# A change to a kernel

A Trainium2 kernel in Tile for eight cores. Each change is traced through the code before it is run; then its result is given, and at the end why.

## The inputs

From the reference program:

~~~python
D_MODEL = 2048
BATCH = 1
SEQ = 256
DEPTH = 2
HEAD_DIM = 128
Q_BLOCK = 128
NORM_EPS = 1e-6
FOX_HEADS = 8
FOX_W = FOX_HEADS * HEAD_DIM
DIFF_HEADS = 4
DIFF_V_DIM = 2 * HEAD_DIM
DIFF_QK_W = DIFF_HEADS * 2 * HEAD_DIM
DIFF_V_W = DIFF_HEADS * DIFF_V_DIM
MLA_HEADS = 8
MLA_Q_RANK = 512
MLA_KV_RANK = 512
MLA_NOPE = 128
MLA_ROPE = 64
MLA_V = 128
ROPE_THETA = 10000.0
MOBA_HEADS = 8
MOBA_W = MOBA_HEADS * HEAD_DIM
MOBA_BLOCK = 256
MOBA_TOPK = 3
MOBA_Q_CHUNK = 16
MEM_LEN = 256
XATTN_HEADS = 4
XATTN_DIM = 128
XATTN_W = XATTN_HEADS * XATTN_DIM
FFN_DIM = 4 * D_MODEL
AB_IN = 3 * FOX_W + FOX_HEADS + 2 * DIFF_QK_W + DIFF_V_W
AB_OUT = FOX_W + DIFF_V_W
CD_IN = MLA_Q_RANK + MLA_KV_RANK + MLA_ROPE + 3 * MOBA_W
CD_OUT = MLA_HEADS * MLA_V + MOBA_W
N_EVEN = (DEPTH + 1) // 2
N_ODD = DEPTH // 2
kernel_name = 'hybrid_fox_diff_mla_moba_trunk'
_drawn_inputs = setup_float32
def setup_float32(seed: int = 0) -> dict:
    key = jax.random.key(0)
    ks = jax.random.split(key, 20)
    nrm = lambda k, shp, sc: jax.random.normal(k, shp, jnp.float32) * sc
    gain = lambda k, shp: 1.0 + 0.02 * jax.random.normal(k, shp, jnp.float32)
    return {
        'x': nrm(ks[0], (BATCH, SEQ, D_MODEL), 1.0),
        'mem': nrm(ks[1], (BATCH, MEM_LEN, D_MODEL), 1.0),
        'mem_norm': gain(ks[2], (D_MODEL,)),
        'mem_wkv': nrm(ks[3], (D_MODEL, 2 * XATTN_W), D_MODEL ** -0.5),
        'norms': gain(ks[4], (DEPTH, 6, D_MODEL)),
        'xattn_wq': nrm(ks[5], (DEPTH, D_MODEL, XATTN_W), D_MODEL ** -0.5),
        'xattn_wo': nrm(ks[6], (DEPTH, XATTN_W, D_MODEL), XATTN_W ** -0.5),
        'ffn_w1': nrm(ks[7], (DEPTH, D_MODEL, FFN_DIM), D_MODEL ** -0.5),
        'ffn_w2': nrm(ks[8], (DEPTH, FFN_DIM, D_MODEL), FFN_DIM ** -0.5),
        'ab_w_in': nrm(ks[9], (N_EVEN, D_MODEL, AB_IN), D_MODEL ** -0.5),
        'ab_w_out': nrm(ks[10], (N_EVEN, AB_OUT, D_MODEL), AB_OUT ** -0.5),
        'fox_b_f': 2.0 + 0.1 * jax.random.normal(ks[11], (N_EVEN, FOX_HEADS), jnp.float32),
        'diff_lambda': nrm(ks[12], (N_EVEN, 4, HEAD_DIM), 0.1),
        'diff_subln': gain(ks[13], (N_EVEN, DIFF_V_DIM)),
        'cd_w_in': nrm(ks[14], (N_ODD, D_MODEL, CD_IN), D_MODEL ** -0.5),
        'cd_w_out': nrm(ks[15], (N_ODD, CD_OUT, D_MODEL), CD_OUT ** -0.5),
        'mla_q_norm': gain(ks[16], (N_ODD, MLA_Q_RANK)),
        'mla_kv_norm': gain(ks[17], (N_ODD, MLA_KV_RANK)),
        'mla_w_uq': nrm(ks[18], (N_ODD, MLA_Q_RANK, MLA_HEADS * (MLA_NOPE + MLA_ROPE)), MLA_Q_RANK ** -0.5),
        'mla_w_ukv': nrm(ks[19], (N_ODD, MLA_KV_RANK, MLA_HEADS * (MLA_NOPE + MLA_V)), MLA_KV_RANK ** -0.5),
    }
def setup_float32(seed=0):
    import zlib
    import numpy as np
    out = dict(_drawn_inputs(seed))
    spreads = {}
    factors = {'fox_b_f': 27.16, 'diff_subln': 4.027, 'mla_q_norm': 8.0, 'mla_kv_norm': 8.0}
    for name, (base, spread) in spreads.items():
        noise = np.random.default_rng([zlib.crc32(name.encode()), seed]).standard_normal(out[name].shape)
        drawn = base * np.exp(spread * noise) if base else spread * noise
        out[name] = __import__('jax').numpy.asarray(drawn.astype(out[name].dtype))
    for name, factor in factors.items():
        out[name] = (out[name] * factor).astype(out[name].dtype)
    return out
def setup_inputs():
    return {k: jnp.asarray(v).astype(jnp.bfloat16) for k, v in setup_float32(0).items()}
~~~

## The kernel

This version passes the check below. Parts that the changes do not touch are left out, as marked.

~~~python
import math
import ml_dtypes
import numpy as np
import concourse.bass as bass
from concourse import mybir
BF = mybir.dt.bfloat16
FH = mybir.dt.float16
F32 = mybir.dt.float32
ALU = mybir.AluOpType
AF = mybir.ActivationFunctionType
AX = mybir.AxisListType.X
EIGHT = ("core_a", "core_b", "hbm")
# ... lines 13 to 18 left out
CT = 128
NCH = 256 // CT
TS = CT // 8
# ... lines 22 to 28 left out
def _tables():
# ... lines 30 to 34 left out
    bias = np.zeros((8, 128, 768), np.float32)
# ... lines 36 to 50 left out
    eye = np.eye(128, dtype=np.float32)
    fold = np.tile(np.eye(64, dtype=np.float32), (2, 2))
# ... lines 53 to 56 left out
    rope = np.concatenate([cos, cos, -sin, sin], axis=0)
    tri = (np.arange(128)[:, None] <= np.arange(128)[None, :]).astype(np.float32)
    cf = np.concatenate([tri, rope], axis=1).astype(np.float32)
    return bias.reshape(1024, 768).astype(ml_dtypes.bfloat16), scal.reshape(1024, 32), cb, cf
def kernel(tc, ins, outs):
    nc = tc.nc
    V, S, G, T, D = nc.vector, nc.scalar, nc.gpsimd, nc.tensor, nc.sync
# ... lines 64 to 69 left out
    pid = D.partition_id()
    import contextlib
    with contextlib.ExitStack() as es:
# ... lines 73 to 75 left out
        kp = es.enter_context(tc.sbuf_pool(name="work", bufs=1))
        pp = es.enter_context(tc.psum_pool(name="psum", bufs=1))
        def mmps(shape, dtype=F32):
            return pp.tile(shape, dtype, name="mm", tag="mm", bufs=4)
        def chps(c, shape, dtype=F32):
# ... lines 81 to 88 stand in the diff
                    one.ins, chain[-depth].name,
                    mybir.DependencyInfo(mybir.DependencyClass.Sync, mybir.DependencyReason.DATA), reason="pace",
                )
            chain.append(one.ins)
        epsb = cp.tile([128, 1], F32, name="epsb")
# ... lines 94 to 98 left out
        D.dma_start(out=cb[:], in_=d_cb[:, :])
        ident, fold = cb[:, 0:128], cb[:, 128:256]
        def rows(name, src, tag):
            t = kp.tile([NCH * TS, 2048], BF, name=name, tag=tag)
            v = src.rearrange("(c q) d -> c q d", c=NCH)
# ... lines 104 to 114 stand in the diff
        c2048, c256, c512, ones = (consts[:, i, :] for i in range(4))
        onesf = cp.tile([128, 1], F32, name="onesf")
        V.memset(onesf[:], 1.0)
        identh = cp.tile([128, 128], FH, name="identh")
# ... lines 119 to 121 left out
        wqk = wp.tile([128, 16, 2, 256], BF, name="wqk0", tag="wa")
        wv = wp.tile([128, 16, 264], BF, name="wv0", tag="wb")
        for g in range(4):
            k = slice(4 * g, 4 * g + 4)
            wload(wqk[:, k, 0, :], wab[:, k, bass.ds(off, 256)])
            wload(wqk[:, k, 1, :], wab[:, k, bass.ds(off + 1024, 256)])
# ... lines 128 to 139 stand in the diff
        tb = cp.tile([128, 3, 256], BF, name="tb")
        D.dma_start(out=tb[:].rearrange("p a k -> p (a k)"), in_=d_bias[bass.ds(pid * 128, 128), :])
        sc = cp.tile([128, 32], F32, name="sc")
# ... lines 143 to 155 stand in the diff
            wxo.append(wp.tile([128, 4, 2048], BF, name=f"wxo{l}", tag="wy"))
            src = ins["xattn_wq"][l].rearrange("(j p) n -> p j n", p=128)
            for g in range(8):
                wload(wxq[l][:, 2 * g:2 * g + 2, :], src[:, 2 * g:2 * g + 2, :])
            for j in range(8):
                n = slice((j % 2) * 1024, (j % 2 + 1) * 1024)
                wload(wxo[l][:, j // 2, n], ins["xattn_wo"][l, (j // 2) * 128:(j // 2 + 1) * 128, n])
        def load_w1(l):
            t = wp.tile([128, 16, 1024], BF, name=f"w1_{l}", tag="w1")
            src = ins["ffn_w1"][l].rearrange("(j p) n -> p j n", p=128)
            for g in range(16):
                wload(t[:, g, :], src[:, g, :])
            w1.append(t)
        def load_w2(l):
            parts = [
                wp.tile([128, 4, 2048], BF, name=f"w2a{l}", tag=("wa", "wx")[l]),
                wp.tile([128, 2, 2048], BF, name=f"w2b{l}", tag="wb"),
                wp.tile([128, 2, 2048], BF, name=f"w2c{l}", tag="wc"),
            ]
            rows_ = [parts[0][:, k] for k in range(4)] + [t[:, k] for t in parts[1:] for k in range(2)]
            for g in range(16):
                n = slice((g % 2) * 1024, (g % 2 + 1) * 1024)
                wload(rows_[g // 2][:, n], ins["ffn_w2"][l, (g // 2) * 128:(g // 2 + 1) * 128, n])
            w2.append(rows_)
        gt = cp.tile([128, 218], BF, name="gt")
        def gains(i):
            p0 = mmps([128, 128], BF)
            T.transpose(p0[:], gr[i][:], ident)
            n = 128 if i == 0 else 90
            V.tensor_copy(gt[:, 128 * i:128 * i + n], p0[:, 0:n])
        def gcol(i):
            return gt[:, 16 * i:16 * i + 16].unsqueeze(2).to_broadcast([128, 16, TS])
        def rsq(dst, src, n, power=-0.5, bias=epsb):
            tmp = kp.tile([128, n], F32, name="lnt", tag=f"lnt{n}", bufs=2)
            S.activation(tmp[:], src, AF.Ln, bias=bias[:])
            S.activation(dst, tmp[:], AF.Exp, scale=power)
        def small(name, c, dtype=F32, bufs=1):
            return kp.tile([128, 16, TS], dtype, name=name, tag=f"{name}{c}", bufs=bufs)
# ... lines 194 to 205 stand in the diff
                st = t
            r = kp.tile([128, TS], F32, name="r", tag=f"r{c}", bufs=2)
            rsq(r[:], st[:], TS, bias=epsb if extra is None else zero)
            return r[:].unsqueeze(1).to_broadcast([128, 16, TS])
        H = [None] * NCH
        E4 = [None] * NCH
        def gained(c, gi):
            hg = small("hgh", c, FH)
            V.tensor_tensor(hg[:], H[c][:], gcol(gi), ALU.mult)
            return hg
# ... lines 216 to 236 stand in the diff
            H[c] = h
        count = [0] * NCH
        def exchange(c, dst, src, **pat):
            count[c] += 1
            with tc.collective(
                replica_groups=GROUPS, shared_outs=[dst], sems=1, stream=f"s{c}_{count[c] % 3}"
            ) as cc:
                inc = cc.remote_dma_broadcast_einops(dst, src, remote_sem=cc.sems[0], **pat)
                cc.wait_inc(cc.sems[0], inc, acquire=[dst])
        def send_u(c, u, tag="U"):
            t = kp.tile([128, 8, 16 * TS], FH, name="U", tag=f"{tag}{c}")
# ... lines 248 to 254 stand in the diff
            return t
        def project_out(c, w, X, nk, dtype=FH):
            yp = kp.tile([128, 8, 16, TS], dtype, name="yp", tag=f"yp{c}")
            for g in range(4):
# ... lines 259 to 266 stand in the diff
                else:
                    S.activation(dst, src, AF.Copy)
            R = kp.tile([128, 8, 16 * TS], dtype, name="R", tag=f"R{c}")
            exchange(c, R[:], yp[:].rearrange("p s j t -> p s (j t)"), rearrange="R P S F -> S P R F")
            return R
        def total(c, R):
# ... lines 273 to 304 stand in the diff
                for i, co in term:
# ... lines 306 to 375 stand in the diff
            for g in range(2):
# ... lines 377 to 388 stand in the diff
        gsub = cp.tile([128, 2], F32, name="gsub")
# ... lines 390 to 396 stand in the diff
            V.reduce_sum(ls[:], lt[:], axis=AX)
            le = cp.tile([128, 2], F32, name="le")
            S.activation(le[:], ls[:], AF.Exp)
            lam = cp.tile([128, 1], F32, name="lam")
            V.scalar_tensor_tensor(lam[:], le[:, 0:1], LAM_INIT, le[:, 1:2], ALU.add, ALU.subtract)
            V.scalar_tensor_tensor(
                coef[:].rearrange("p a b -> p (a b)"), sc[:, 8:12], lam[:], sc[:, 4:8], ALU.mult, ALU.add
# ... lines 404 to 417 stand in the diff
            az = kp.tile([CT, 8], F32, name="az", tag="az")
            V.scalar_tensor_tensor(az[:], z[:], -1.0, z[:], ALU.mult, ALU.max)
            ez = kp.tile([CT, 8], F32, name="ez", tag="ez")
# ... lines 421 to 425 left out
            V.scalar_tensor_tensor(lf[:], z[:], 0.0, lz[:], ALU.min, ALU.subtract)
            ll = kp.tile([CT, 2, 8], F32, name="ll", tag="ll")
            V.tensor_tensor(ll[:], sc[:CT, 12:28].rearrange("p (a b) -> p a b", a=2),
# ... lines 429 to 439 stand in the diff
                for i in range(2):
                    V.tensor_scalar(CUM[:, i, cs], cps[:, i, :], CUM[:, i, c * CT - 1:c * CT], None, ALU.add)
            nk = CT * (c + 1)
            bias = kp.tile([CT, 2, nk], F32, name="bias", tag=f"bias{c}")
            V.tensor_tensor(bias[:], CUM[:, :, 0:nk], tb[:CT, 0:1, 256 - nk:].to_broadcast([CT, 2, nk]), ALU.add)
            return bias
        def scores(c, parts, scales, bias):
            nk = CT * (c + 1)
# ... lines 448 to 455 stand in the diff
                for i in range(2):
                    V.scalar_tensor_tensor(sb[:, i, :], sp[:, i, :], scales[i], bias[:, i, :], ALU.mult, ALU.add)
            return sb
        def values(c, PT, v):
# ... lines 460 to 495 stand in the diff
            wload(wuq[:, :, 0:192], suq[:, :, bass.ds(pid * 192, 192)])
            wload(wuq[:, :, 192:224], suq[:, :, bass.ds(pid * 192 + 160, 32)])
# ... lines 498 to 505 stand in the diff
        KN = ap.tile([128, 256], FH, name="KN")
        QN = ap.tile([128, 2, 256], FH, name="QN")
        V1 = ap.tile([CT, NCH, 2, 128], FH, name="V1")
        gtf = cp.tile([128, 8], F32, name="gtf")
        wug = []
        def fold_gains():
            V.tensor_copy(gtf[:], gt[:, 208:216])
            t = wp.tile([128, 2, 4, 256], FH, name="wug", tag="wmk")
            wug.extend((t[:, 0], t[:, 1]))
# ... lines 515 to 579 stand in the diff
            sb = scores(c, [
# ... lines 581 to 647 stand in the diff
                for j in range(8):
                    T.transpose(px[:, j * 128:(j + 1) * 128], hb[:, 8 * g + j, :], ident)
                if g:
                    V.tensor_copy(tok[:, g * 1024:(g + 1) * 1024], px[:])
                else:
                    S.activation(tok[:, g * 1024:(g + 1) * 1024], px[:], AF.Copy)
# ... lines 654 to 656 stand in the diff
~~~

## The check

Each version is built for the chip and then run in the instruction-level simulator with its race detector on. The run must end, and the outputs must be finite and agree with the reference within bounds. A version can fail by a data race, a semaphore race, a deadlock, NaN or inf, wrong values, a read of memory that it has not written, or a refusal by the build. The simulator fills memory that was never written with NaN and refuses most reads of bytes that still belong to an earlier tile. Tile gives a tile its slot at its first write; tiles of one tag take their slots in the order in which the code first writes them, while other ready work may be reordered; a deadlock over slots is found when the kernel is built. The race detector takes semaphore waits and drains, with what follows from them, as order. Queue order serves between TensorE's matmuls and transposes, except in the row-tile case below; on another engine it does not order a compute instruction's write after an earlier compute instruction's read, whatever the distance. It also counts as data races, when nothing orders them, two engines on one PSUM bank and 32-partition quadrant, reads included; two matmuls from different row tiles of one tiling mode into one bank and quadrant; and two Pool instructions in which different Q7 cores both read or both write the same 16 partitions, the cores being counted from each operand's start partition. A wait on an engine's compute instruction covers its earlier compute instructions. Most reads of SBUF or PSUM bytes last written under another tensor's name are refused, padding included.

## Change 1, to the kernel above

~~~diff
--- before.py
+++ after.py
@@ -81,8 +81,37 @@
             return pp.tile(shape, dtype, name="ch", tag=f"ch{c}", bufs=2)
         def first_last(i, n):
             return dict(start=i == 0, stop=i == n - 1)
+        clock = [0.0]
+        def mm(o, lhsT, rhs, **flags):
+            n = math.prod(o.shape[1:])
+            clock[0] += max(0.027, n / 1950.0) * (4 if rhs.dtype == F32 else 1)
+            T.matmul(o, lhsT, rhs, **flags)
+        def chain_in(w):
+            return (0, clock[0] + w)
+        def bulk_in(w):
+            return (2, clock[0] + w)
+        done = set()
+        stage = [0] * (NCH + 1)
+        def interleave(threads):
+            state = [[(2, 0.0), n, t] for n, t in enumerate(threads)]
+            while state:
+                free = [x for x in state if not isinstance(x[0], str)]
+                for x in state:
+                    if isinstance(x[0], str) and x[0] in done:
+                        x[0] = (0, clock[0])
+                        free.append(x)
+                now = [x for x in free if x[0][1] <= clock[0]]
+                if now:
+                    x = min(now, key=lambda x: (x[0][0], stage[x[1]], x[1]))
+                else:
+                    x = min(free, key=lambda x: x[0][1])
+                    clock[0] = x[0][1]
+                try:
+                    x[0] = next(x[2])
+                except StopIteration:
+                    state.remove(x)
         chain = []
-        def wload(dst, src, depth=4):
+        def wload(dst, src, depth=3):
             one = D.dma_start(out=dst, in_=src)
             if len(chain) >= depth:
                 tc.add_manual_dep(
@@ -104,11 +133,17 @@
             for c in range(NCH):
                 D.dma_start(out=t[c * TS:(c + 1) * TS, :], in_=v[c, bass.ds(pid * TS, TS), :])
             return t
-        xr = rows("xr", ins["x"][0], "yp0")
+        xr = rows("xr", ins["x"][0], "R0")
+        memr = rows("memr", ins["mem"][0], "R1")
         gr = [kp.tile([128, 128], BF, name=f"gr{i}") for i in range(2)]
         nrows = ins["norms"].rearrange("l n (j p) -> (l n j) p", p=128)
         V.memset(gr[1][:], 0.0)
         D.dma_start(out=gr[0][:], in_=nrows[0:128, :])
+        D.dma_start(out=gr[1][0:64, :], in_=nrows[128:192, :])
+        D.dma_start(out=gr[1][64:80, :], in_=ins["mem_norm"].rearrange("(j p) -> j p", p=128))
+        D.dma_start(out=gr[1][80:84, :], in_=ins["mla_q_norm"].rearrange("a (j p) -> (a j) p", p=128))
+        D.dma_start(out=gr[1][84:88, :], in_=ins["mla_kv_norm"].rearrange("a (j p) -> (a j) p", p=128))
+        D.dma_start(out=gr[1][88:90, :], in_=ins["diff_subln"].rearrange("a (j p) -> (a j) p", p=128))
         consts = cp.tile([128, 4, 128], BF, name="consts")
         for i, v in enumerate((1 / 2048, 1 / 256, 1 / 512, 1.0)):
             V.memset(consts[:, i, :], v)
@@ -128,12 +163,6 @@
             wload(wv[:, k, 0:256], wab[:, k, bass.ds(off + 2048, 256)])
             if g == 0:
                 wload(wv[:, :, 256:264], wab[:, :, 3072:3080])
-                D.dma_start(out=gr[1][0:64, :], in_=nrows[128:192, :])
-                D.dma_start(out=gr[1][64:80, :], in_=ins["mem_norm"].rearrange("(j p) -> j p", p=128))
-                D.dma_start(out=gr[1][80:84, :], in_=ins["mla_q_norm"].rearrange("a (j p) -> (a j) p", p=128))
-                D.dma_start(out=gr[1][84:88, :], in_=ins["mla_kv_norm"].rearrange("a (j p) -> (a j) p", p=128))
-                D.dma_start(out=gr[1][88:90, :], in_=ins["diff_subln"].rearrange("a (j p) -> (a j) p", p=128))
-        memr = rows("memr", ins["mem"][0], "yp1")
         cf = cp.tile([128, 384], F32, name="cf")
         D.dma_start(out=cf[:], in_=d_cf[:, :])
         tri, rope = cf[:, 0:128], cf[:, 128:384]
@@ -143,13 +172,18 @@
         D.dma_start(out=sc[:], in_=d_scal[bass.ds(pid * 128, 128), :])
         bfb = cp.tile([128, 8], BF, name="bfb")
         D.dma_start(out=bfb[:], in_=ins["fox_b_f"][0:1, :].to_broadcast([128, 8]))
-        lamt = kp.tile([128, 512], BF, name="lamt", tag="sb")
+        lamt = kp.tile([128, 512], BF, name="lamt", tag="sb0")
         D.dma_start(out=lamt[:], in_=ins["diff_lambda"].rearrange("a f d -> a (f d)").to_broadcast([128, 512]))
         wo0 = wp.tile([128, 2, 2048], BF, name="wo0", tag="wout")
-        for j in range(2):
-            wload(wo0[:, j], ins["ab_w_out"][0, j * 128:(j + 1) * 128, :])
         wmk = wp.tile([128, 16, 128], BF, name="wmk")
-        wload(wmk[:], ins["mem_wkv"].rearrange("(j p) n -> p j n", p=128))
+        for g in range(4):
+            k = slice(4 * g, 4 * g + 4)
+            wload(wmk[:, k], ins["mem_wkv"].rearrange("(j p) n -> p j n", p=128)[:, k])
+        def load_wo(t, rows_):
+            for j in range(2):
+                for n in (slice(0, 1024), slice(1024, 2048)):
+                    wload(t[:, j, n], rows_(j)[:, n])
+        load_wo(wo0, lambda j: ins["ab_w_out"][0, j * 128:(j + 1) * 128, :])
         wxq, wxo, w1, w2 = [], [], [], []
         def load_x(l):
             wxq.append(wp.tile([128, 16, 512], BF, name=f"wxq{l}", tag=("wx", "wa")[l]))
@@ -194,12 +228,13 @@
         def meansq(c, src):
             sq = small("sq", c, BF)
             S.activation(sq[:], src, AF.Square)
+            yield chain_in(0.45)
             st = chps(c, [128, TS])
             for j in range(16):
-                T.matmul(st[:], c2048, sq[:, j, :], **first_last(j, 16))
+                mm(st[:], c2048, sq[:, j, :], **first_last(j, 16))
             return st
         def rinv(c, src, extra=None):
-            st = meansq(c, src)
+            st = yield from meansq(c, src)
             if extra is not None:
                 t = kp.tile([128, TS], F32, name="msx", tag=f"msx{c}")
                 V.tensor_tensor(t[:], st[:], extra[:], ALU.add)
@@ -216,21 +251,21 @@
         def norm(c, src, gi):
             hg = small("hg", c)
             V.tensor_tensor(hg[:], src, gcol(gi), ALU.mult)
-            r = rinv(c, src)
+            r = yield from rinv(c, src)
             u = small("u", c, FH, bufs=2)
             V.tensor_tensor(u[:], hg[:], r, ALU.mult)
             return u
         def eps_unscaled(c):
-            st = meansq(c, H[c][:])
+            st = yield from meansq(c, H[c][:])
             ms = kp.tile([128, TS], F32, name="ms", tag=f"ms{c}")
             V.tensor_scalar(ms[:], st[:], EPS, None, ALU.add)
             e4 = kp.tile([128, TS], F32, name="e4", tag=f"e4{c}")
             V.scalar_tensor_tensor(e4[:], ms[:], EPS, ms[:], ALU.mult, ALU.mult)
             return e4
         def update(c, y, gi, extra=None):
-            r = rinv(c, y, extra)
             yg = small("yg", c)
             V.tensor_tensor(yg[:], y, gcol(gi), ALU.mult)
+            r = yield from rinv(c, y, extra)
             V.tensor_tensor(yg[:], yg[:], r, ALU.mult)
             h = small("h", c, bufs=2)
             V.tensor_tensor(h[:], H[c][:], yg[:], ALU.add)
@@ -248,7 +283,7 @@
             exchange(c, t[:], u[:].rearrange("p j t -> p (j t)"), repeat="R p f -> S p R f")
             return t[:].rearrange("p r (j t) -> p j r t", t=TS)
         def contiguous(c, U):
-            t = kp.tile([128, 16, CT], FH, name="Uc", tag="Uc")
+            t = kp.tile([128, 16, CT], FH, name="Uc", tag=f"yp{c}")
             for g in range(4):
                 k = slice(4 * g, 4 * g + 4)
                 V.tensor_copy(t[:, k, :].rearrange("p j (r t) -> p j r t", t=TS), U[:, k])
@@ -259,8 +294,10 @@
                 y = mmps([128, 4, CT])
                 for j in range(4):
                     for k in range(nk):
-                        T.matmul(y[:, j, :], w[k][:, (4 * g + j) * 128:(4 * g + j + 1) * 128], X[:, k, :],
+                        mm(y[:, j, :], w[k][:, (4 * g + j) * 128:(4 * g + j + 1) * 128], X[:, k, :],
                                  **first_last(j * nk + k, 4 * nk))
+                    if nk == 8 or j == 3:
+                        yield bulk_in(0)
                 dst, src = yp[:, :, 4 * g:4 * g + 4, :], y[:].rearrange("p j (s t) -> p s j t", t=TS)
                 if g % 2:
                     V.tensor_copy(dst, src)
@@ -273,32 +310,31 @@
             eye = identh[:] if R.dtype == FH else ident
             y = chps(c, [128, 16, TS])
             for s in range(8):
-                T.matmul(y[:].rearrange("p j t -> p (j t)"), eye, R[:, s, :], **first_last(s, 8))
+                mm(y[:].rearrange("p j t -> p (j t)"), eye, R[:, s, :], **first_last(s, 8))
             return y[:]
         def own(t):
             ps = mmps([128, 16, NCH * TS])
             for j in range(16):
-                T.matmul(ps[:, j, :], t[:, j * 128:(j + 1) * 128], ident[0:NCH * TS, 0:NCH * TS], **first_last(j, 16))
+                mm(ps[:, j, :], t[:, j * 128:(j + 1) * 128], ident[0:NCH * TS, 0:NCH * TS], **first_last(j, 16))
             return [ps[:, :, c * TS:(c + 1) * TS] for c in range(NCH)]
         def softmax_pt(c, sb, np_, nk, kb, heads, coefs):
-            nm = kp.tile([128, heads], F32, name="nm", tag="nm", bufs=2)
+            nm = kp.tile([128, heads], F32, name="nm", tag=f"nm{c}")
             V.reduce_max(nm[:np_], sb, axis=AX, negate=True)
-            P = kp.tile([128, heads, nk], FH, name="P", tag="P", bufs=2)
-            sm = kp.tile([128, heads], F32, name="sm", tag="sm", bufs=2)
+            P = kp.tile([128, heads, nk], FH, name="P", tag=f"P{c}")
+            sm = kp.tile([128, heads], F32, name="sm", tag=f"sm{c}")
             for i in range(heads):
                 S.activation(P[:np_, i, :], sb[:, i, :], AF.Exp, bias=nm[:np_, i:i + 1], scale=1.0,
                              accum_out=sm[:np_, i:i + 1])
-            rs = kp.tile([128, heads], F32, name="rs", tag="rs", bufs=2)
+            rs = kp.tile([128, heads], F32, name="rs", tag=f"rs{c}")
             V.reciprocal(rs[:np_], sm[:np_])
-            dg = kp.tile([128, 4, 128], FH, name="dg", tag="dg", bufs=2)
+            dg = kp.tile([128, 4, 128], FH, name="dg", tag=f"dg{c}")
             if coefs is not None:
-                cc = kp.tile([128, 2, 2], F32, name="cc", tag="cc")
+                cc = kp.tile([128, 2, 2], F32, name="cc", tag=f"cc{c}")
                 V.tensor_tensor(cc[:np_], coefs[:np_], rs[:np_].unsqueeze(1).to_broadcast([np_, 2, 2]), ALU.mult)
                 terms = [[(0, cc[:np_, j, 0:1]), (1, cc[:np_, j, 1:2])] for j in range(2)]
             else:
                 terms = [[(i, rs[:np_, i:i + 1])] for i in range(heads)]
-            nt = nk // kb
-            pt = chps(c, [128, nt, len(terms), np_])
+            n_terms = sum(len(x) for x in terms)
             n = 0
             dgs = []
             for term in terms:
@@ -306,70 +342,58 @@
                     V.tensor_scalar(dg[:np_, n, :np_], identh[:np_, :np_], co, None, ALU.mult)
                     dgs.append((i, n))
                     n += 1
+            nt = nk // kb
+            yield chain_in(0.95 + heads * nk / 512 * 1.1 + 0.17 * n_terms)
+            pt = chps(c, [128, nt, len(terms), np_])
             per = len(terms[0])
             seq = [(t, j, q) for t in range(nt) for j in range(len(terms)) for q in range(per)]
             for x, (t, j, q) in enumerate(seq):
                 i, n = dgs[j * per + q]
-                T.matmul(pt[:kb, t, j, :], P[:np_, i, t * kb:(t + 1) * kb], dg[:np_, n, :np_], **first_last(x, len(seq)))
-            PT = kp.tile([128, nt, len(terms), np_], FH, name="PT", tag="PT", bufs=2)
+                mm(pt[:kb, t, j, :], P[:np_, i, t * kb:(t + 1) * kb], dg[:np_, n, :np_], **first_last(x, len(seq)))
+            PT = kp.tile([128, nt, len(terms), np_], FH, name="PT", tag=f"PT{c}")
             S.activation(PT[:kb], pt[:kb], AF.Copy)
+            yield chain_in(0.3 + nt * len(terms) * np_ / 1000)
             return PT
         memK = ap.tile([128, 8, 256], FH, name="memK")
         memV = ap.tile([128, 2, 4, 128], FH, name="memV")
         qz = [ap.tile([128, 640], FH, name=f"qz{c}") for c in range(NCH)]
         for t in qz:
             G.memset(t[:], 0.0)
-        def mem_kv(MU):
-            mk = kp.tile([128, 256], FH, name="mk")
-            kps = mmps([128, 256])
-            n = 0
-            for c in range(NCH):
-                for k in range(16):
-                    T.matmul(kps[:, c * CT:(c + 1) * CT], wmk[:, k, :], MU[c][:, k], **first_last(n, 16 * NCH))
-                    n += 1
-            V.tensor_copy(mk[:], kps[:])
-            exchange(0, memK[:], mk[:], repeat="R p f -> S p R f")
-        def mem_values():
-            for t in range(2):
-                vp = mmps([128, 4, 128], FH)
-                for i in range(4):
-                    T.transpose(vp[:, i, :], memK[:, 4 + i, t * 128:(t + 1) * 128], identh[:])
-                V.tensor_copy(memV[:, t], vp[:])
         def xattn(c, l):
             u = gained(c, 6 * l + 2)
-            r = rinv(c, H[c][:])
+            r = yield from rinv(c, H[c][:])
             qp = chps(c, [128, 4, TS])
             for i in range(4):
                 for k in range(16):
-                    T.matmul(qp[:, i, :], wxq[l][:, k, i * 128:(i + 1) * 128], u[:, k, :],
-                             **first_last(16 * i + k, 64))
+                    mm(qp[:, i, :], wxq[l][:, k, i * 128:(i + 1) * 128], u[:, k, :], **first_last(16 * i + k, 64))
             V.scalar_tensor_tensor(qz[c][:].rearrange("p (i x) -> p i x", i=4)[:, :, 0:TS], qp[:], SCALE,
                                    r[:, 0:4], ALU.mult, ALU.mult)
+            yield chain_in(0.4)
             sp = chps(c, [128, 256])
             for i in range(4):
-                T.matmul(sp[:], qz[c][:, i * 128:(i + 1) * 128], memK[:, i, :], **first_last(i, 4))
-            PT = softmax_pt(c, sp[:].unsqueeze(1), 128, 256, 128, 1, None)
+                mm(sp[:], qz[c][:, i * 128:(i + 1) * 128], memK[:, i, :], **first_last(i, 4))
+            PT = yield from softmax_pt(c, sp[:].unsqueeze(1), 128, 256, 128, 1, None)
             o = chps(c, [128, 4, TS])
             n = 0
             for i in range(4):
                 for t in range(2):
-                    T.matmul(o[:, i, :], memV[:, t, i, :], PT[:, t, 0, 32 * i:32 * i + TS], **first_last(n, 8))
+                    mm(o[:, i, :], memV[:, t, i, :], PT[:, t, 0, 32 * i:32 * i + TS], **first_last(n, 8))
                     n += 1
             ox = kp.tile([128, 4, TS], FH, name="ox", tag=f"ox{c}")
             V.tensor_copy(ox[:], o[:])
+            yield chain_in(0.4)
             y = chps(c, [128, 16, TS])
             for j in range(16):
                 for i in range(4):
-                    T.matmul(y[:, j, :], wxo[l][:, i, j * 128:(j + 1) * 128], ox[:, i, :], **first_last(4 * j + i, 64))
+                    mm(y[:, j, :], wxo[l][:, i, j * 128:(j + 1) * 128], ox[:, i, :], **first_last(4 * j + i, 64))
             return y[:]
         def middle(c, l, R):
-            with tc.high_priority():
-                return middle_(c, l, R)
-        def middle_(c, l, R):
-            update(c, total(c, R), 6 * l + 1)
-            update(c, xattn(c, l), 6 * l + 3)
+            yield from update(c, total(c, R), 6 * l + 1)
+            y = yield from xattn(c, l)
+            yield from update(c, y, 6 * l + 3)
             U = send_u(c, gained(c, 6 * l + 4))
-            E4[c] = eps_unscaled(c)
+            E4[c] = yield from eps_unscaled(c)
+            yield bulk_in(3.6)
             return U
         def ffn(c, l, U):
             hd = kp.tile([128, 8, CT], BF, name="hd", tag=f"hd{c}")
@@ -377,12 +401,16 @@
                 hp = mmps([128, 4, CT])
                 for m in range(4):
                     for k in range(16):
-                        T.matmul(hp[:, m, :], w1[l][:, k, (4 * g + m) * 128:(4 * g + m + 1) * 128], U[:, k],
+                        if k == 8:
+                            yield bulk_in(0)
+                        mm(hp[:, m, :], w1[l][:, k, (4 * g + m) * 128:(4 * g + m + 1) * 128], U[:, k],
                                  **first_last(16 * m + k, 64))
+                    yield bulk_in(0)
                 rl = kp.tile([128, 4, CT], FH, name="rl", tag="rl", bufs=2)
                 S.activation(rl[:], hp[:], AF.Relu)
                 V.tensor_tensor(hd[:, 4 * g:4 * g + 4, :], rl[:], rl[:], ALU.mult)
-            return project_out(c, w2[l], hd, 8, BF)
+            yield bulk_in(1.1)
+            return (yield from project_out(c, w2[l], hd, 8, BF))
         QK = ap.tile([128, 4, 256], FH, name="QK")
         VT = ap.tile([CT, NCH, 256], FH, name="VT")
         CUM = ap.tile([CT, 2, 256], F32, name="CUM")
@@ -390,7 +418,7 @@
         coef = cp.tile([128, 2, 2], F32, name="coef")
         def setup_scalars():
             V.tensor_scalar(gsub[:], gt[:, 216:218], sc[:, 2:3], sc[:, 1:2], ALU.mult, ALU.add)
-            lt = kp.tile([128, 2, 128], F32, name="lt", tag="bias0")
+            lt = kp.tile([128, 2, 128], F32, name="lt", tag="sb1")
             lam4 = lamt[:].rearrange("p (a b d) -> p a b d", a=2, b=2)
             V.tensor_tensor(lt[:], lam4[:, :, 0, :], lam4[:, :, 1, :], ALU.mult)
             ls = cp.tile([128, 2], F32, name="ls")
@@ -404,14 +432,17 @@
             )
         def inproj0(c, U):
             cs = slice(c * CT, (c + 1) * CT)
+            yield (2, max(clock[0], 11.0))
             qk = mmps([128, 4, CT])
             vp = mmps([CT, 264])
             Uc = contiguous(c, U)
             for k in range(16):
+                if k % 4 == 0 and k:
+                    yield (2, max(clock[0], 11.0 + 2.35 * (k // 4)))
                 for m in range(4):
-                    T.matmul(qk[:, m, :], wqk[:, k, m // 2, (m % 2) * 128:(m % 2 + 1) * 128], U[:, k],
-                             **first_last(4 * k + m, 64))
-                T.matmul(vp[:], Uc[:, k, :], wv[:, k, :], **first_last(k, 16))
+                    mm(qk[:, m, :], wqk[:, k, m // 2, (m % 2) * 128:(m % 2 + 1) * 128], U[:, k],
+                       **first_last(4 * k + m, 64))
+                mm(vp[:], Uc[:, k, :], wv[:, k, :], **first_last(k, 16))
             S.activation(QK[:, :, cs], qk[:], AF.Copy)
             z = kp.tile([CT, 8], F32, name="z", tag="z", bufs=2)
             V.tensor_tensor(z[:], vp[:, 256:264], bfb[:CT], ALU.add)
@@ -429,11 +460,12 @@
                             lf[:].unsqueeze(1).to_broadcast([CT, 2, 8]), ALU.mult)
             l2 = kp.tile([CT, 2], F32, name="l2", tag="l2")
             V.reduce_sum(l2[:], ll[:], axis=AX)
-            LB = kp.tile([CT, 2, CT], F32, name="LB", tag="LB")
+            LB = kp.tile([CT, 2, CT], F32, name="LB", tag=f"LB{c}")
             V.tensor_copy(LB[:], l2[:].unsqueeze(2).to_broadcast([CT, 2, CT]))
+            yield chain_in(2.4)
             cps = chps(c, [CT, 2, CT])
             for i in range(2):
-                T.matmul(cps[:, i, :], LB[:, i, :], tri[:CT, :CT], **first_last(i, 2))
+                mm(cps[:, i, :], LB[:, i, :], tri[:CT, :CT], **first_last(i, 2))
             if c == 0:
                 V.tensor_copy(CUM[:, :, cs], cps[:])
             else:
@@ -448,8 +480,8 @@
             sp = chps(c, [CT, 2, nk])
             seq = [(i, q, k) for i, ps in enumerate(parts) for q, k in ps]
             for n, (i, q, k) in enumerate(seq):
-                T.matmul(sp[:, i, :], q, k, **first_last(n, len(seq)))
-            sb = kp.tile([CT, 2, nk], F32, name="sb", tag="sb")
+                mm(sp[:, i, :], q, k, **first_last(n, len(seq)))
+            sb = kp.tile([CT, 2, nk], F32, name="sb", tag=f"sb{c}")
             if scales[0] == scales[1]:
                 V.scalar_tensor_tensor(sb[:], sp[:], scales[0], bias, ALU.mult, ALU.add)
             else:
@@ -460,36 +492,41 @@
             o = chps(c, [128, 2, CT])
             seq = [(j, t) for j in range(2) for t in range(c + 1)]
             for n, (j, t) in enumerate(seq):
-                T.matmul(o[:, j, :], v(t, j), PT[:CT, t, j, :], **first_last(n, len(seq)))
+                mm(o[:, j, :], v(t, j), PT[:CT, t, j, :], **first_last(n, len(seq)))
             return o
         def attn0(c, bias):
             nk = CT * (c + 1)
             cs = slice(c * CT, (c + 1) * CT)
             sb = scores(c, [[(QK[:, i, cs], QK[:, 2 + i, 0:nk])] for i in range(2)], (SCALE, SCALE), bias[:])
-            PT = softmax_pt(c, sb[:], CT, nk, CT, 2, coef[:])
+            PT = yield from softmax_pt(c, sb[:], CT, nk, CT, 2, coef[:])
             o = values(c, PT, lambda t, j: VT[:, t, j * 128:(j + 1) * 128])
-            sq = kp.tile([128, 2, CT], BF, name="osq", tag="lsq")
+            sq = kp.tile([128, 2, CT], BF, name="osq", tag=f"bias{c}")
             S.activation(sq[:], o[:], AF.Square)
+            yield chain_in(0.45)
             st = chps(c, [128, CT])
             for j in range(2):
-                T.matmul(st[:], c256, sq[:, j, :], **first_last(j, 2))
+                mm(st[:], c256, sq[:, j, :], **first_last(j, 2))
             ro = kp.tile([128, CT], F32, name="ro", tag="ro")
             rsq(ro[:], st[:], CT, sc[:, 0:1])
             og = kp.tile([128, 2, CT], FH, name="og", tag=f"og{c}")
             for j in range(2):
                 V.scalar_tensor_tensor(og[:, j, :], o[:, j, :], gsub[:, j:j + 1], ro[:], ALU.mult, ALU.mult)
+            yield bulk_in(1.5)
             return og
         L1 = {}
         def load_mixer1():
             wcd = ins["cd_w_in"][0].rearrange("(j p) n -> p j n", p=128)
             wl = wp.tile([128, 16, 256], BF, name="wl", tag="wy")
             wm = wp.tile([128, 16, 3, 128], BF, name="wm", tag="wx")
-            wload(wl[:, :, 0:128], wcd[:, :, bass.ds(pid * 128, 128)])
+            quarters = [slice(4 * g, 4 * g + 4) for g in range(4)]
+            for k in quarters:
+                wload(wl[:, k, 0:128], wcd[:, k, bass.ds(pid * 128, 128)])
             wload(wl[:, :, 128:192], wcd[:, :, 1024:1088])
             wload(wl[:, :, 192:224], wcd[:, :, 1056:1088])
             wload(wl[:, :, 224:256], wcd[:, :, 1024:1056])
-            for i in range(3):
-                wload(wm[:, :, i, :], wcd[:, :, bass.ds(pid * 128 + 1088 + 1024 * i, 128)])
+            for k in quarters:
+                for i in range(3):
+                    wload(wm[:, k, i, :], wcd[:, k, bass.ds(pid * 128 + 1088 + 1024 * i, 128)])
             wuq = wp.tile([128, 4, 256], BF, name="wuq")
             wuk = wp.tile([128, 4, 256], BF, name="wuk")
             suq = ins["mla_w_uq"][0].rearrange("(j p) n -> p j n", p=128)
@@ -498,8 +535,7 @@
             wload(wuq[:, :, 224:256], suq[:, :, bass.ds(pid * 192 + 128, 32)])
             wload(wuk[:], ins["mla_w_ukv"][0].rearrange("(j p) n -> p j n", p=128)[:, :, bass.ds(pid * 256, 256)])
             wo1 = wp.tile([128, 2, 2048], BF, name="wo1", tag="wout")
-            for j in range(2):
-                wload(wo1[:, j], ins["cd_w_out"][0][bass.ds(pid * 128 + 1024 * j, 128), :])
+            load_wo(wo1, lambda j: ins["cd_w_out"][0][bass.ds(pid * 128 + 1024 * j, 128), :])
             L1.update(wl=wl, wm=wm, wuq=wuq, wuk=wuk, wo1=wo1)
         MQK = ap.tile([128, 2, 256], FH, name="MQK")
         KR = ap.tile([128, 256], FH, name="KR")
@@ -515,65 +551,73 @@
             for i, w in enumerate((L1["wuq"], L1["wuk"])):
                 for j in range(4):
                     V.tensor_scalar(wug[i][:, j, :], w[:, j, :], gtf[:, 4 * i + j:4 * i + j + 1], None, ALU.mult)
-        def latents(c, U):
+        def mixer_in(c, U):
             cs = slice(c * CT, (c + 1) * CT)
-            lp = mmps([128, 2, CT])
+            Uc = contiguous(c, U)
             for m in range(2):
+                lp = mmps([128, CT])
                 for k in range(16):
-                    T.matmul(lp[:, m, :], L1["wl"][:, k, m * 128:(m + 1) * 128], U[:, k], **first_last(16 * m + k, 32))
-            lg = kp.tile([128, CT], FH, name="lg", tag=f"lg{c}")
-            S.activation(lg[:], lp[:, 0, :], AF.Copy)
-            LAT = kp.tile([128, 8, CT], FH, name="LAT", tag=f"hd{c}")
-            exchange(c, LAT[:], lg[:], repeat="R p f -> S p R f")
-            kb = kp.tile([128, CT], FH, name="kb", tag="kb")
-            V.tensor_tensor(kb[:], lp[:, 1, :], rope[:, cs], ALU.mult)
-            kr = chps(c, [128, CT])
-            T.matmul(kr[:], fold, kb[:], start=True, stop=True)
-            V.tensor_copy(KR[:, cs], kr[:])
-            return LAT
-        def moba_in(c, U):
-            cs = slice(c * CT, (c + 1) * CT)
+                    if k == 8:
+                        yield bulk_in(0)
+                    mm(lp[:], L1["wl"][:, k, m * 128:(m + 1) * 128], U[:, k], **first_last(k, 16))
+                if m == 0:
+                    lg = kp.tile([128, CT], FH, name="lg", tag=f"lg{c}")
+                    S.activation(lg[:], lp[:], AF.Copy)
+                    LAT = kp.tile([128, 8, CT], FH, name="LAT", tag=f"hd{c}")
+                    exchange(c, LAT[:], lg[:], repeat="R p f -> S p R f")
+                yield bulk_in(0)
+            kb = kp.tile([128, CT], FH, name="kb", tag=f"kb{c}")
+            V.tensor_tensor(kb[:], lp[:], rope[:, cs], ALU.mult)
             mq = mmps([128, 2, CT])
             vp = mmps([CT, 128])
-            Uc = contiguous(c, U)
             for k in range(16):
+                if k % 4 == 0:
+                    yield bulk_in(0)
                 for m in range(2):
-                    T.matmul(mq[:, m, :], L1["wm"][:, k, m, :], U[:, k], **first_last(2 * k + m, 32))
-                T.matmul(vp[:], Uc[:, k, :], L1["wm"][:, k, 2, :], **first_last(k, 16))
+                    mm(mq[:, m, :], L1["wm"][:, k, m, :], U[:, k], **first_last(2 * k + m, 32))
+                mm(vp[:], Uc[:, k, :], L1["wm"][:, k, 2, :], **first_last(k, 16))
+            kr = chps(c, [128, CT])
+            mm(kr[:], fold, kb[:], start=True, stop=True)
+            V.tensor_copy(KR[:, cs], kr[:])
             V.tensor_copy(MQK[:, :, cs], mq[:])
             S.activation(V1[:, c, 1, :], vp[:], AF.Copy)
+            yield chain_in(0.3)
+            return LAT
         def mla_up(c, LAT):
             cs = slice(c * CT, (c + 1) * CT)
-            sq = kp.tile([128, 8, CT], BF, name="lsq", tag="lsq")
-            sp = chps(c, [128, 2, CT])
+            sq = kp.tile([128, 8, CT], BF, name="lsq", tag=f"bias{c}")
             for i in range(2):
                 S.activation(sq[:, 4 * i:4 * i + 4, :], LAT[:, 4 * i:4 * i + 4, :], AF.Square)
-                for j in range(4):
-                    T.matmul(sp[:, i, :], c512, sq[:, 4 * i + j, :], **first_last(4 * i + j, 8))
-            ln = kp.tile([128, 2, CT], F32, name="lln", tag="lln")
-            S.activation(ln[:], sp[:], AF.Ln, bias=epsb[:])
-            rr = kp.tile([128, 2, CT], F32, name="lrr", tag="lrr")
-            S.activation(rr[:], ln[:], AF.Exp, scale=-0.5)
-            cps = chps(c, [CT, 1])
-            T.matmul(cps[:], rr[0:1, 1, :], onesf[0:1, 0:1], start=True, stop=True)
-            col = kp.tile([CT, 1], F32, name="lcol", tag="lcol")
-            V.tensor_copy(col[:], cps[:])
             up = mmps([128, 4, CT])
             vp = mmps([CT, 128])
             n = 0
             for k in range(4):
                 for m in range(2):
-                    T.matmul(up[:, m, :], wug[0][:, k, m * 128:(m + 1) * 128], LAT[:, k, :], **first_last(n, 12))
+                    mm(up[:, m, :], wug[0][:, k, m * 128:(m + 1) * 128], LAT[:, k, :], **first_last(n, 12))
                     n += 1
-                T.matmul(up[:, 2, :], wug[1][:, k, 0:128], LAT[:, 4 + k, :], **first_last(n, 12))
+                mm(up[:, 2, :], wug[1][:, k, 0:128], LAT[:, 4 + k, :], **first_last(n, 12))
                 n += 1
-                T.matmul(vp[:], LAT[:, 4 + k, :], wug[1][:, k, 128:256], **first_last(k, 4))
+                mm(vp[:], LAT[:, 4 + k, :], wug[1][:, k, 128:256], **first_last(k, 4))
+            yield chain_in(0.2)
+            sp = chps(c, [128, 2, CT])
+            for i in range(8):
+                mm(sp[:, i // 4, :], c512, sq[:, i, :], **first_last(i, 8))
+            ln = kp.tile([128, 2, CT], F32, name="lln", tag=f"sb{c}")
+            S.activation(ln[:], sp[:], AF.Ln, bias=epsb[:])
+            rr = kp.tile([128, 2, CT], F32, name="lrr", tag=f"lrr{c}")
+            S.activation(rr[:], ln[:], AF.Exp, scale=-0.5)
+            yield chain_in(1.0)
+            cps = chps(c, [CT, 1])
+            mm(cps[:], rr[0:1, 1, :], onesf[0:1, 0:1], start=True, stop=True)
+            col = kp.tile([CT, 1], F32, name="lcol", tag=f"lcol{c}")
+            V.tensor_copy(col[:], cps[:])
             rt = kp.tile([128, CT], F32, name="rt", tag="rt")
             V.tensor_tensor(rt[:], rr[:, 0, :], rope[:, cs], ALU.mult)
             V.tensor_tensor(QN[:, 0, cs], up[:, 0, :], rr[:, 0, :], ALU.mult)
             V.tensor_tensor(QN[:, 1, cs], up[:, 1, :], rt[:], ALU.mult)
             V.tensor_tensor(KN[:, cs], up[:, 2, :], rr[:, 1, :], ALU.mult)
             S.activation(V1[:, c, 0, :], vp[:], AF.Copy, scale=col[:])
+            yield chain_in(1.1)
         def attn1(c):
             nk = CT * (c + 1)
             cs = slice(c * CT, (c + 1) * CT)
@@ -581,67 +625,114 @@
                 [(QN[:, 0, cs], KN[:, 0:nk]), (QN[:, 1, cs], KR[:, 0:nk])],
                 [(MQK[:, 0, cs], MQK[:, 1, 0:nk])],
             ], (MLA_SCALE, SCALE), tb[:CT, 1:3, 256 - nk:])
-            PT = softmax_pt(c, sb[:], CT, nk, CT, 2, None)
+            PT = yield from softmax_pt(c, sb[:], CT, nk, CT, 2, None)
             o = values(c, PT, lambda t, j: V1[:, t, j, :])
             og = kp.tile([128, 2, CT], FH, name="og", tag=f"og{c}")
             V.tensor_copy(og[:], o[:])
+            yield bulk_in(0.55)
             return og
         chunks = range(NCH)
         load_x(0)
         load_w1(0)
         load_w2(0)
-        gains(0)
-        xp = own(xr)
-        U = []
-        for c in chunks:
+        xps = []
+        def memory():
+            while "x sent" not in done:
+                yield "x sent"
+            yield chain_in(0.3)
+            gains(1)
+            mp = own(memr)
+            MU = []
+            mh = [small("mh", c) for c in chunks]
+            for c in chunks:
+                V.tensor_copy(mh[c][:], mp[c])
+            for c in chunks:
+                MU.append((yield from norm(c, mh[c][:], 12)))
+            yield (1, 17.0)
+            MU = [send_u(c, MU[c], tag="R") for c in chunks]
+            while "kv0" not in done:
+                yield "kv0"
+            yield (1, clock[0])
+            mk = kp.tile([128, 256], FH, name="mk")
+            kps = mmps([128, 256])
+            n = 0
+            for c in range(NCH):
+                for k in range(16):
+                    mm(kps[:, c * CT:(c + 1) * CT], wmk[:, k, :], MU[c][:, k], **first_last(n, 16 * NCH))
+                    n += 1
+                yield (1, clock[0])
+            V.tensor_copy(mk[:], kps[:])
+            exchange(0, memK[:], mk[:], repeat="R p f -> S p R f")
+            done.add("mem sent")
+            yield (1, clock[0] + 6.0)
+            for t in range(2):
+                vp = mmps([128, 4, 128], FH)
+                for i in range(4):
+                    T.transpose(vp[:, i, :], memK[:, 4 + i, t * 128:(t + 1) * 128], identh[:])
+                V.tensor_copy(memV[:, t], vp[:])
+                yield (1, clock[0] + 0.2)
+            done.add("mem")
+        def trunk(c):
+            last = c == NCH - 1
+            if c == 0:
+                yield (0, 4.2)
+                gains(0)
+                xps.extend(own(xr))
+            else:
+                yield f"x{c - 1}"
             h = small("h", c, bufs=2)
-            V.tensor_copy(h[:], xp[c])
+            V.tensor_copy(h[:], xps[c])
             H[c] = h
-            U.append(send_u(c, norm(c, h[:], 0)))
-        gains(1)
-        setup_scalars()
-        mp = own(memr)
-        MU = []
-        for c in chunks:
-            mh = small("mh", c)
-            V.tensor_copy(mh[:], mp[c])
-            MU.append(send_u(c, norm(c, mh[:], 12), tag="R"))
-        bias = [inproj0(c, U[c]) for c in chunks]
-        mem_kv(MU)
-        R = []
-        for c in chunks:
-            with tc.high_priority():
-                og = attn0(c, bias[c])
-            R.append(project_out(c, [wo0[:, 0], wo0[:, 1]], og, 2))
-        mem_values()
-        U = [middle(c, 0, R[c]) for c in chunks]
-        load_mixer1()
-        R = [ffn(c, 0, U[c]) for c in chunks]
-        load_w1(1)
-        fold_gains()
-        LAT = []
-        U = []
-        for c in chunks:
-            with tc.high_priority():
-                update(c, total(c, R[c]), 5, E4[c])
-                U.append(send_u(c, norm(c, H[c][:], 6)))
-        for c in chunks:
-            LAT.append(latents(c, U[c]))
-            moba_in(c, U[c])
-        load_x(1)
-        load_w2(1)
-        R = []
-        for c in chunks:
-            with tc.high_priority():
-                mla_up(c, LAT[c])
-                og = attn1(c)
-            R.append(project_out(c, [L1["wo1"][:, 0], L1["wo1"][:, 1]], og, 2))
-        U = [middle(c, 1, R[c]) for c in chunks]
-        R = [ffn(c, 1, U[c]) for c in chunks]
-        for c in chunks:
-            update(c, total(c, R[c]), 11, E4[c])
-            hb = small("hb", c, BF, bufs=1)
+            done.add(f"x{c}")
+            U = send_u(c, (yield from norm(c, h[:], 0)))
+            if last:
+                done.add("x sent")
+            bias = yield from inproj0(c, U)
+            done.add(f"kv{c}")
+            if c:
+                yield f"kv{c - 1}"
+            if c == 0:
+                setup_scalars()
+            og = yield from attn0(c, bias)
+            R = yield from project_out(c, [wo0[:, 0], wo0[:, 1]], og, 2)
+            yield chain_in(4.5)
+            if "mem" not in done:
+                yield "mem"
+            U = yield from middle(c, 0, R)
+            if last:
+                load_mixer1()
+            stage[c] = 1
+            R = yield from ffn(c, 0, U)
+            stage[c] = 2
+            if last:
+                load_w1(1)
+            yield chain_in(4.2)
+            yield from update(c, total(c, R), 5, E4[c])
+            U = send_u(c, (yield from norm(c, H[c][:], 6)))
+            yield bulk_in(4.4)
+            if c == 0:
+                fold_gains()
+            LAT = yield from mixer_in(c, U)
+            done.add(f"in{c}")
+            if last:
+                load_x(1)
+                load_w2(1)
+            yield from mla_up(c, LAT)
+            done.add(f"up{c}")
+            if c:
+                yield f"up{c - 1}"
+            og = yield from attn1(c)
+            R = yield from project_out(c, [L1["wo1"][:, 0], L1["wo1"][:, 1]], og, 2)
+            yield chain_in(4.2)
+            U = yield from middle(c, 1, R)
+            stage[c] = 3
+            R = yield from ffn(c, 1, U)
+            stage[c] = 4
+            yield chain_in(4.2)
+            yield from update(c, total(c, R), 11, E4[c])
+            hb = small("hb", c, BF)
             V.tensor_copy(hb[:], H[c][:])
+            yield chain_in(1.0)
             tok = kp.tile([TS, 2048], BF, name="tok", tag=f"yp{c}")
             for g in range(2):
                 px = mmps([TS, 1024], BF)
@@ -654,3 +745,6 @@
             ot = kp.tile([CT, 2048], BF, name="ot", tag=f"R{c}")
             exchange(c, ot[:], tok[:], repeat="R p f -> S (R p) f")
             D.dma_start(out=out[0, c * CT:(c + 1) * CT, :], in_=ot[:])
+            yield bulk_in(0)
+        with tc.manual_schedule(engines={mybir.EngineType.PE, mybir.EngineType.DVE, mybir.EngineType.Activation}):
+            interleave([trunk(0), trunk(1), memory()])
~~~

### Trace

1. The hunks, in order.
- `mm`, `chain_in`, `bulk_in`, `interleave`: a build-time clock and a generator scheduler. `wload` pacing depth goes from 4 to 3.
- `xr` moves to tag `R0` and `memr` to `R1`. The `gr[1]` DMAs come earlier.
- `lamt` takes tag `sb0`. `wmk` is loaded in quarters and each row block of `wo0` in halves, after `wmk`.
- `meansq`, `rinv`, `norm`, `update`, `eps_unscaled` become generators. `yg` is written before `rinv`.
- `Uc` takes tag `yp{c}`. `project_out`, `softmax_pt`, `xattn`, `middle`, `ffn` yield, and the softmax tags become per chunk.
- `lt` takes `sb1`; `sb{c}`, `LB{c}`, `bias{c}` (for `osq` and `lsq`), `lrr{c}`, `lcol{c}` and `kb{c}` become per chunk.
- `latents` and `moba_in` merge into `mixer_in`; `mla_up` is reordered.
- The main loop becomes `trunk(0)`, `trunk(1)`, `memory()` under `manual_schedule` for PE, DVE and Activation.

2. What the fixed order means. Data dependencies point backwards in the emitted order. A cycle can arise when a tile's slot is freed only by an instruction emitted after that tile's first write, or after a consumer of it, on an in-order engine. So the shared tags matter, among them `mm` (4), `ch{c}` (2), `R{c}`, `sb{c}`, `hg{c}`, and the weight tags.

3. Scheduler start. All three threads begin at (2, 0.0). trunk 0 yields (0, 4.2), trunk 1 yields "x0", memory yields "x sent". At 4.2 trunk 0 emits `gains(0)`, `own(xr)` (16 × 0.027 = 0.43), and `h`. The norms of both chunks follow, and "x sent" is set near 5.9. Memory then emits `gains(1)`, `own(memr)` and both norms between about 6.2 and 8, while both trunks wait for 11.0 in `inproj0`. So `hg{c}`, `sq{c}` and `ch{c}` are not held by a trunk when memory's `norm` borrows them. `gt` columns 128 to 217 are written before `setup_scalars` reads 216:218.

4. `inproj0` by hand. Four k steps cost 4 × (4 × 0.0656 + 0.135) = 1.59.
- trunk 0: 11.0 to 12.6, next at 13.35. trunk 1: 12.6 to 14.2.
- trunk 0: to 15.8, then, by index, again to 17.4; it yields 18.05.
- Memory, at (1, 17.0), sends MU. trunk 1 runs to 19.0.
- trunk 0's last piece ends at 20.5 and it yields (0, 22.9). trunk 1 ends at 23.7 and yields (0, 26.1).
- trunk 0 resumes first, writes its `CUM` half and sets "kv0".
The chunk 1 read of `CUM[:, i, c * CT - 1:c * CT]` therefore comes after the write.

5. Does `R0` close a cycle? Its order would be fatal as xr, project_out's R, MU: `total(c, R)` stands after "mem", and "mem" needs MU. Step 4 puts `send_u(c, MU[c], tag="R")` at 17.0, while `project_out` comes only after "kv0", beyond 22.9. The order is xr, MU0, R, and MU's matmuls precede `total` on TensorE. `R1` runs memr, MU1, R; `own(memr)` stands before MU1. Closed.

6. `mm` slots. `inproj0` keeps `qk` and `vp` across yields in both trunks: four. Is a fifth live at once? `kps` waits for "kv0", when both trunks' `qk` and `vp` have been through their last matmuls, and trunk 1's final segment (to 23.7) is emitted too. The z read and the `QK` copy stand in that segment; part of it (421 to 425) is left out, but it precedes the yield. The earlier `p0` and `mp` tiles are copied out in their own segment. Later holdings: `mixer_in` has one `lp`, read into `lg` or `kb` before `mq` and `vp`, so two; `mla_up` holds `up` and `vp` over three yields, so two; `project_out` and `ffn` one. Two trunks never exceed four, and memory is finished by then. Slots come from a free pool, not by rotation, so a long-held pair does not block the others.

7. `ch{c}` slots. In `update`, `y` has its last reads before the yield, and `st` comes after it: two are enough. In `attn0`, `o` and `st`: two. In `xattn`, `sp` is read by the Exp before the yield that precedes `pt`. In `mla_up`, `sp` is read by `ln` before `cps`. The four-slot `mm` and two two-slot tags make 8 banks. The widest, `pt` for chunk 1, is 2 × 2 × 128 × 4 = 2048 bytes, one bank.

8. Moved SBUF tags. `lamt` in `sb0` is read in `setup_scalars`, which trunk 0 emits before its `scores`. `lt` in `sb1` is emitted in the segment that sets "kv0", with no yield between, and trunk 1 waits for "kv0" before its `sb`. `osq` takes `bias{c}` after `scores` has read the bias. `Uc` follows, in one thread, the earlier `yp{c}` users. `ro`, `rt`, `rl`, `az`, `ll` and `lnt` are shared, but written and read inside one segment. `LB`, which lives over a yield, became per chunk.

9. Space. `Uc` gives back 4096 bytes, `lsq` 2048, `lln` 1024, P and PT shrink; `sb`, `LB`, `lrr` and `bias0` each add about 1024. The total falls.

10. Python lists filled by the other thread. Could trunk 0 use `L1` too early? trunk 1's `middle` is priority 0 and ends near 56, while trunk 0's `ffn` alone costs 256 × 0.0656 = 16.8 from about 51. `load_mixer1` comes first. `w1[1]` is appended when trunk 1 leaves `ffn` 0, stage 1, which beats trunk 0's stage 2 mixer work.

11. `wxq[1]` is the tight one: `load_x(1)` waits for trunk 1's `mixer_in`. Counting from the end of trunk 1's `ffn` 0: trunk 0's `mixer_in` ends near 6.3, `mla_up` near 11, `attn1` near 14, `project_out` near 17, then `chain_in(4.2)` gives 21.3. trunk 1's `mixer_in` starts near 12.7, costs 5.3, yields to trunk 0's 2.1, and ends near 20.6. trunk 0 touches `wxq[1]` only after `total`, `update` and `rinv`, near 24. About 3 units to spare by estimate, and trunk 0's delays also let trunk 1 run.

12. Weight slots. `wl` in `wy` waits for `wxo0` readers, `wm` in `wx` for `wxq0`; both trunks' `xattn` precede their `mixer_in`. `wug` in `wmk` waits for `kps`, done before "mem". `wug` has 2 × 4 × 256 × 2 = 4096 bytes, as `wmk` has. No TensorE wait on a newer tile precedes the readers of the older one.

13. Accumulation and banks. Interleaved column groups share a tile and a bank in `qk`, `mq` and `up`, and each of these tiles has `start` on its first matmul only, which is what the PSUM page of the Trainium skill asks of groups sharing a bank. `lp` now uses `first_last(k, 16)` with a tile per m, consistent. In `update`, DVE and ScalarE both read `y`; Tile orders same-bank pairs on two engines.

14. Cross-thread data. `attn0(1)` waits for "kv0" and `attn1(1)` for "up0", after which `QK`, `VT`, `KR`, `KN`, `MQK` and `V1` of chunk 0 have been emitted. `memV` and `memK` come before "mem", which both trunks await. Exchanges share `count[c]`, but the emitted order is identical on every core.

15. Weighing. The riskiest access is MU in `R{c}` under the fixed order, closed by `yield (1, 17.0)` preceding `inproj0`'s 18.05; next is `wxq[1]`, closed by estimate. The semaphore handling inside the collectives is not printed. No fault is found; the forecast is a pass.

Verdict before the run: it passes the check (chance of passing: 79 in 100).

### Result

The version passed the check.

## Why change 1 passed

A near version deadlocked:

~~~text
concourse.bass_interp.DeadlockException: Deadlock detected!
Tile lt_648 (needed by I-649, InstTensorTensor from kernel.py::423) is waiting for a slot of tag 'bias0' of pool 'work' (bufs=1); all of that tag's slots are held by bias_645.
Tile R_2117 (needed by I-2118, InstRemoteDMABroadcastHostgenTriggerAnt from kernel.py::276) is waiting for a slot of tag 'R1' of pool 'work' (bufs=1); all of that tag's slots are held by R_893.
Tile wl_1519 (needed by I-1521, InstDMACopy from kernel.py::115) is waiting for a slot of tag 'wy' of pool 'wts' (bufs=1); all of that tag's slots are held by wxo0_196.
[cut]
~~~

From that version to this one:

~~~diff
--- before.py
+++ after.py
@@ -419,5 +419,5 @@
         def setup_scalars():
             V.tensor_scalar(gsub[:], gt[:, 216:218], sc[:, 2:3], sc[:, 1:2], ALU.mult, ALU.add)
-            lt = kp.tile([128, 2, 128], F32, name="lt", tag="bias0")
+            lt = kp.tile([128, 2, 128], F32, name="lt", tag="sb1")
             lam4 = lamt[:].rearrange("p (a b d) -> p a b d", a=2, b=2)
             V.tensor_tensor(lt[:], lam4[:, :, 0, :], lam4[:, :, 1, :], ALU.mult)
@@ -554,19 +554,19 @@
         def mixer_in(c, U):
             cs = slice(c * CT, (c + 1) * CT)
-            lp = mmps([128, 2, CT])
             Uc = contiguous(c, U)
             for m in range(2):
+                lp = mmps([128, CT])
                 for k in range(16):
                     if k == 8:
                         yield bulk_in(0)
-                    mm(lp[:, m, :], L1["wl"][:, k, m * 128:(m + 1) * 128], U[:, k], **first_last(16 * m + k, 32))
+                    mm(lp[:], L1["wl"][:, k, m * 128:(m + 1) * 128], U[:, k], **first_last(k, 16))
                 if m == 0:
                     lg = kp.tile([128, CT], FH, name="lg", tag=f"lg{c}")
-                    S.activation(lg[:], lp[:, 0, :], AF.Copy)
+                    S.activation(lg[:], lp[:], AF.Copy)
                     LAT = kp.tile([128, 8, CT], FH, name="LAT", tag=f"hd{c}")
                     exchange(c, LAT[:], lg[:], repeat="R p f -> S p R f")
                 yield bulk_in(0)
             kb = kp.tile([128, CT], FH, name="kb", tag=f"kb{c}")
-            V.tensor_tensor(kb[:], lp[:, 1, :], rope[:, cs], ALU.mult)
+            V.tensor_tensor(kb[:], lp[:], rope[:, cs], ALU.mult)
             mq = mmps([128, 2, CT])
             vp = mmps([CT, 128])
~~~

The easiest break is a one-slot tag shared inside the fixed order. `trunk` calls `setup_scalars()` after `inproj0` has written `bias` and before `attn0`, whose `scores` is the last reader of `bias`. DVE is among the engines of `tc.manual_schedule`, so the emitted order holds.

The near version gave `lt` the tag `bias0`. Its message names the pair: lt_648, needed by I-649, waits for the slot held by bias_645. That slot is freed only by the read in `scores`, which stands behind I-649 on the same engine. The rule comes from the message and the code: a tile must not wait for a slot whose last reader is ordered after that tile's own write.

The line that holds is `tag="sb1"` on `lt`. Its reader `V.reduce_sum(ls[:], lt[:], axis=AX)` is emitted at once, and trunk 1 writes its `sb` under `sb{c}` only after `yield f"kv{c - 1}"`, so `sb1` is free by then.

In the kernel before the change `lt` had `bias0` too; there `setup_scalars()` stood before `bias = [inproj0(c, U[c]) for c in chunks]`.

The waits of R_2117 and wl_1519 likely follow from the first. The `lp` split likely has no part in this deadlock; not run alone.

On a chip. No chip run of this version is shown, and a pass in the simulator leaves that open.

The trace in hindsight. The forecast was right. Step 8 decided it, with step 2's rule: it found `lt` in `sb1` and trunk 1 held by "kv0" before its `sb`. It did not say that `bias0` would have been fatal there.

Step 6 is false at "`mla_up` holds `up` and `vp` over three yields": they cross two, `chain_in(0.2)` and `chain_in(1.0)`; `chain_in(1.1)` comes after their last reads. The count of two tiles stands. Its "memory is finished by then" is not guaranteed for layer 0's `project_out`, which `trunk` runs before it waits for "mem"; with one `mm` tile for each trunk there, and memory's `kps` or `vp`, the count stays within four.

Step 10 calls trunk 1's `middle` priority 0, but its last yield is `bulk_in(3.6)`, priority 2. `load_mixer1` stands after that yield; there `stage`, 0 for trunk 1 against 1 for trunk 0, puts trunk 1 first.

Steps 10 and 11 rest on estimated times; the pass settles that the lists were filled in time. Steps 6 and 14 rest partly on left-out lines for the reads of `vp` and the write of `VT`; the pass settles those for the simulator.

To carry over. When a change fixes the emission order of an engine and moves a call, check for each one-slot tag that the earlier tile's last reader is not ordered after the next tile's first write.
